# A change to a kernel

A Trainium2 kernel in raw Bass. Each change is traced through the code before it is run; then its result is given, and at the end why.

## The inputs

From the reference program:

~~~python
D_MODEL = 1024
BATCH = 1
SEQ = 1024
DEPTH = 1
D_PLE = 256
GLA_HEADS = 4
GLA_DK = 64
GLA_DV = 128
GLA_KEY = GLA_HEADS * GLA_DK
GLA_VAL = GLA_HEADS * GLA_DV
GLA_GATE_RANK = 16
GLA_GATE_NORM = 16.0
GLA_CHUNK = 64
POOL_WINDOWS = (2, 4, 8, 16)
POOL_GROUPS = len(POOL_WINDOWS)
POOL_WIDTH = D_MODEL - GLA_VAL
POOL_GC = POOL_WIDTH // POOL_GROUPS
D_MIX = GLA_VAL + POOL_WIDTH
D_IN = 2 * GLA_KEY + 2 * GLA_VAL + GLA_GATE_RANK + POOL_WIDTH
D_FF = ((8 * D_MODEL + 3 * 256 - 1) // (3 * 256)) * 256
EPS = 1e-6
kernel_name = "hybrid_gla_multiscale_pool_block"
_drawn_inputs = setup_inputs
def setup_inputs(seed: int = 0) -> dict:
    key = jax.random.key(seed)
    ks = jax.random.split(key, 20)
    f32 = jnp.float32
    def nrm(k, shape, fan_in):
        return jax.random.normal(k, shape, f32) * (fan_in ** -0.5)
    def gain(k, shape):
        return 1.0 + 0.02 * jax.random.normal(k, shape, f32)
    return {
        "x": jax.random.normal(ks[0], (BATCH, SEQ, D_MODEL), f32),
        "p": jax.random.normal(ks[1], (DEPTH, BATCH, SEQ, D_PLE), f32),
        "ln_mix": gain(ks[2], (DEPTH, D_MODEL)),
        "w_in": nrm(ks[3], (DEPTH, D_MODEL, D_IN), D_MODEL),
        "w_gate_lr": nrm(ks[4], (DEPTH, GLA_GATE_RANK, GLA_KEY), GLA_GATE_RANK),
        "b_gate": 0.1 * jax.random.normal(ks[5], (DEPTH, GLA_KEY), f32),
        "gla_norm": gain(ks[6], (DEPTH, GLA_DV)),
        "w_pool": nrm(ks[7], (DEPTH, POOL_GROUPS, POOL_GC, POOL_GC), POOL_GC),
        "pool_scale": gain(ks[8], (DEPTH, POOL_WIDTH)),
        "w_out": nrm(ks[9], (DEPTH, D_MIX, D_MODEL), D_MIX),
        "ln_ffn": gain(ks[10], (DEPTH, D_MODEL)),
        "w_ffn_gate": nrm(ks[11], (DEPTH, D_MODEL, D_FF), D_MODEL),
        "w_ffn_up": nrm(ks[12], (DEPTH, D_MODEL, D_FF), D_MODEL),
        "w_ffn_down": nrm(ks[13], (DEPTH, D_FF, D_MODEL), D_FF),
        "ln_ple": gain(ks[14], (DEPTH, D_MODEL)),
        "w_ple_gate": nrm(ks[15], (DEPTH, D_MODEL, D_MODEL), D_MODEL),
        "w_ple_proj": nrm(ks[16], (DEPTH, D_PLE, D_MODEL), D_PLE),
        "ln_final": gain(ks[17], (D_MODEL,)),
    }
def setup_inputs(seed=0):
    import zlib
    import numpy as np
    out = dict(_drawn_inputs(seed))
    spreads = {}
    factors = {'ln_mix': 3.132,
     'b_gate': 3.434,
     'gla_norm': 66.372,
     'pool_scale': 59.291,
     'ln_ffn': 13.971,
     'ln_ple': 200.0,
     'ln_final': 23.755,
     'w_ple_gate': 24.136,
     'p': 8.0,
     'w_ple_proj': 8.0}
    for name, (base, spread) in spreads.items():
        noise = np.random.default_rng([zlib.crc32(name.encode()), seed]).standard_normal(out[name].shape)
        drawn = base * np.exp(spread * noise) if base else spread * noise
        out[name] = __import__('jax').numpy.asarray(drawn.astype(out[name].dtype))
    for name, factor in factors.items():
        out[name] = (out[name] * factor).astype(out[name].dtype)
    return out
~~~

## The kernel

This version passes the check below. Parts that the changes do not touch are left out, as marked.

~~~python
from contextlib import ExitStack
import concourse.bass as bass
from concourse import mybir
F32 = mybir.dt.float32
F32R = mybir.dt.float32r
U32 = mybir.dt.uint32
ALU = mybir.AluOpType
ACT = mybir.ActivationFunctionType
P = 128
T = 1024
D = 1024
KT = D // P
TC = 512
NC = T // TC
# ... lines 15 to 22 left out
BW = 256
BT = BW // P
# ... lines 25 to 31 left out
NEAR = len(LEVELS) - 1
GROUPS = FF // BW
KB = 1024
OFF_V, OFF_G, OFF_LR = 2 * KEY, 2 * KEY + VAL, 2 * KEY + 2 * VAL
OFF_U = OFF_LR + RANK
Z_Q, Z_K, Z_U, Z_G = 0, 2, 8, 12
BLOCKS_IN = [(OFF_LR, 1), (KEY, 2), (0, 2), (OFF_U, 2), (OFF_U + BW, 2), (OFF_V, 2), (OFF_V + BW, 2), (OFF_G, 2),
# ... lines 39 to 44 stand in the diff
FILLS_AFTER[3, 1] = [("diag", 0)]
for _lev in range(NEAR):
    for _half in range(2):
        _at = (3 + (_lev + 1) // 2, 2 * ((_lev + 1) % 2) + 1)
        FILLS_AFTER[_at] = FILLS_AFTER.get(_at, []) + [(_lev, 2 * _half), (_lev, 2 * _half + 1)]
FILLS_AFTER[6, 2] = [("near", 0)]
for _j in range(4):
# ... lines 52 to 57 left out
NORM_FILLS = 2 * NC
FILL = {}
for _key in sorted(FILLS_AFTER):
    for _fill in FILLS_AFTER[_key]:
        FILL[_fill] = NORM_FILLS + len(FILL)
F_MIX_END = NORM_FILLS + len(FILL)
def const_rows():
    import numpy as np
    ident = np.eye(P, dtype=np.float32)
    tri = np.triu(np.ones((P, P), np.float32)) / 16.0
# ... lines 68 to 75 left out
    return np.ascontiguousarray(np.concatenate([ident, tri] + masks + [inv], axis=1))
def hybrid_block(nc, x_t, p_t, gains_in, w_in, w_gate_lr, b_gate, w_pool, w_out, w_ffn_gate, w_ffn_up,
                 w_ffn_down, w_ple_gate, w_ple_proj, consts, out):
    ctx = ExitStack()
    with ctx:
# ... lines 81 to 95 left out
        gu_hi = at("gu_hi", [P, BT, T], A0 + 48 * KB, F32R)
        gu_lo = at("gu_lo", [P, BT, T], A0 + 56 * KB, F32R)
# ... lines 98 to 101 left out
        end_hi = at("end_hi", [P, BT, T], A0 + 24 * KB, F32R)
        end_lo = at("end_lo", [P, BT, T], A0 + 32 * KB, F32R)
        ple_t = at("ple_t", [P, 2, TC], A0 + 48 * KB)
        g_raw = [at(f"g_raw{s}", [P, KT * BW], A0 + o * KB) for s, o in enumerate((0, 40))]
        g_hi = [at(f"g_hi{s}", [P, KT * BW], A0 + o * KB, F32R) for s, o in enumerate((8, 24))]
        g_lo = [at(f"g_lo{s}", [P, KT * BW], A0 + o * KB, F32R) for s, o in enumerate((16, 32))]
# ... lines 108 to 125 left out
        e_hi = at("e_hi", [P, KT, T], B0, F32R)
        e_lo = at("e_lo", [P, KT, T], B0 + 32 * KB, F32R)
# ... lines 128 to 134 left out
        w_raw = [at(f"w_raw{s}", [P, KT * BW], o) for s, o in enumerate(slot_at)]
# ... lines 136 to 162 left out
        rms_all = sm("rms_all", [P, T])
        ident = sm("ident", [P, P])
        ones = sm("ones", [P, P])
# ... lines 166 to 168 left out
        stat = sm("stat", [P, 4, KT])
# ... lines 170 to 182 left out
        gate_c = at("gate_c", [P, BT, T], squares_at)
        assert small[0] <= nc.sbuf_usable_end, small[0]
        pb = [ctx.enter_context(nc.psum_tensor(f"pb{i}", [P, TC], F32)) for i in range(8)]
        def sem(name):
            return ctx.enter_context(nc.semaphore(name))
        class Ring:
            def __init__(self, name, first):
                self.filled, self.drained, self.first = sem(name + "_filled"), sem(name + "_drained"), first
            def bank(self, n):
                return pb[self.first + n % 4]
            def claim(self, n):
                if not isinstance(n, int) or n >= 4:
                    nc.tensor.wait_ge(self.drained, n - 3)
# ... lines 196 to 199 left out
        F_NORM1, F_NORM2 = 0, F_MIX_END
        F_DOWN = F_NORM2 + 3
        F_NORM3 = F_DOWN + 16 * GROUPS
        F_NORM4 = F_NORM3 + NORM_FILLS
        proj, aux = Ring("proj", 0), Ring("aux", 4)
        BANK_X, BANK_W, BANK_Y, BANK_V = (proj.bank(U_OUT + 12 + j) for j in range(4))
        SWAPPED = (BANK_X, BANK_V), (BANK_V, BANK_X)
        OPEN_X, OPEN_W, OPEN_V = (BANK_X, BANK_V), (BANK_W, aux.bank(F_NORM2 + 3)), BANK_Y
        w_landed = [sem(f"w_landed{s}") for s in range(2)]
        w_hi_ready = [sem(f"w_hi_ready{s}") for s in range(2)]
        w_lo_ready = [sem(f"w_lo_ready{s}") for s in range(2)]
        a_landed, b_landed, d_landed = sem("a_landed"), sem("b_landed"), sem("d_landed")
        ent_hi, ent_lo, sum_done = sem("ent_hi"), sem("ent_lo"), sem("sum_done")
        prod_done, copy_done, c_done = sem("prod_done"), sem("copy_done"), sem("c_done")
        t1_diff, f12_ready, t_sum, t_hi, t_lo = sem("t1_diff"), sem("f12_ready"), sem("t_sum"), sem("t_hi"), sem("t_lo")
        gate_scaled, up_scaled = sem("gate_scaled"), sem("up_scaled")
        g_landed = [sem(f"g_landed{s}") for s in range(2)]
        g_hi_ready = [sem(f"g_hi_ready{s}") for s in range(2)]
        g_lo_ready = [sem(f"g_lo_ready{s}") for s in range(2)]
        pp_landed, pp_hi_ready, pp_lo_ready = sem("pp_landed"), sem("pp_hi_ready"), sem("pp_lo_ready")
        x_landed = [sem(f"x_landed{n}") for n in range(16)]
        small_landed, ident_landed, gate_w_landed, mixer_landed, p_landed = (
            sem("small_landed"), sem("ident_landed"), sem("gate_w_landed"), sem("mixer_landed"), sem("p_landed"))
        x_back, out_stored = [sem(f"x_back{k}") for k in range(KT)], sem("out_stored")
        ones_ready, gl_zero = sem("ones_ready"), sem("gl_zero")
        key_landed, key_hi, key_lo = [sem(f"key_landed{p}") for p in range(4)], sem("key_hi"), sem("key_lo")
        lr_zero, lr_landed, lr_ready = sem("lr_zero"), sem("lr_landed"), sem("lr_ready")
        x_hi_done, x_lo_done, x_sq, x_sum = sem("x_hi_done"), sem("x_lo_done"), sem("x_sq"), sem("x_sum")
        root_ready, recip_ready, diag_ready = sem("root_ready"), sem("recip_ready"), sem("diag_ready")
        soft_ready, log_ready, last_ready = sem("soft_ready"), sem("log_ready"), sem("last_ready")
        diff_ready, exp_ready, scaled_ready, exp_b_ready, q_ready = (
            sem("diff_ready"), sem("exp_ready"), sem("scaled_ready"), sem("exp_b_ready"), sem("q_ready"))
        qk_ready, diag_part, near_ready, near_part = (
            sem("qk_ready"), sem("diag_part"), sem("near_ready"), sem("near_part"))
        kv_step, silu_ready = sem("kv_step"), sem("silu_ready")
        window_step, window_ready, pooled_ready = sem("window_step"), sem("window_ready"), sem("pooled_ready")
        y_hi, y_lo = sem("y_hi"), sem("y_lo")
        o_squared, o_var, o_root, o_recip, o_scaled, o_hi, o_lo = (
            sem("o_squared"), sem("o_var"), sem("o_root"), sem("o_recip"), sem("o_scaled"), sem("o_hi"), sem("o_lo"))
        f_hi_done, f_lo_done, f_sq, f_sum = sem("f_hi_done"), sem("f_lo_done"), sem("f_sq"), sem("f_sum")
# ... lines 240 to 248 stand in the diff
        def out_tile(n):
            return (n % 2, n // 2) if n < 4 else (n // NC, n % NC)
        OUT_AT = {out_tile(n): n for n in range(16)}
        def pair_order(n, half):
            return 4 * (n // 2) + 2 * half + n % 2
        def ple_tile(n):
            return (n // NC, n % NC) if n < 12 else (6 + n % 2, (n - 12) // 2)
        def both(c):
            return slice(c * TC, (c + 1) * TC)
# ... lines 258 to 266 left out
        OPEN_AT = {key: e for e, key in enumerate(OPENING)}
# ... lines 268 to 282 left out
        def down_weights(e):
            return r_hi[e % RING][:].rearrange("p (k n) -> p k n", k=BT), r_lo[e % RING][:].rearrange("p (k n) -> p k n", k=BT)
# ... lines 285 to 289 left out
        def _(sp):
            def load(s, n, dst, src):
                if not (isinstance(n, int) and n == 0):
                    sp.wait_ge(w_lo_ready[s], n)
                sp.dma_start(dst, src).then_inc(w_landed[s], 16)
            def block_load(b):
                s, n = slot_of(b)
                if b == 3:
                    sp.wait_ge(key_lo, 4)
# ... lines 299 to 303 left out
            sp.dma_start(gains_all[:], gains_in).then_inc(small_landed, 16)
            for n in range(16):
                k, c = n % KT, n // KT
                sp.dma_start(h[:, k, both(c)], x_t[k][:, both(c)]).then_inc(x_landed[n], 16)
                if n in (0, 2, 4, 6):
                    piece = key_piece(n // 2)
                    sp.dma_start(w_raw[1][:, piece], w_in[:, BLOCK_AT[1] + piece.start:BLOCK_AT[1] + piece.stop]
                                 ).then_inc(key_landed[n // 2], 16)
                if n == 7:
                    sp.dma_start(lr_raw[:], w_in[:, BLOCK_AT[0]:BLOCK_AT[1]].rearrange("p (k n) -> p k n", k=KT)
                                 ).then_inc(lr_landed, 16)
                    sp.dma_start(ident[:], consts[:, 0:P]).then_inc(ident_landed, 16)
            block_load(2)
            sp.dma_start(tri[:], consts[:, P:2 * P]).then_inc(gate_w_landed, 16)
            sp.wait_ge(gl_zero, 1)
            for g in range(4):
                sp.dma_start(w_gl[32 * g:32 * g + RANK, :], w_gate_lr[0]).then_inc(gate_w_landed, 16)
            sp.dma_start(bias[:], b_gate.broadcast_to([P, KEY])).then_inc(gate_w_landed, 16)
            sp.wait_ge(x_sum, 16)
            nm = len(LEVELS) * P // 2
            sp.dma_start(masks[:], consts[:, 2 * P:2 * P + nm].rearrange("p (l n) -> p l n", n=P // 2)
                         ).then_inc(mixer_landed, 16)
            sp.dma_start(inv_t[:], consts[:, 2 * P + nm:]).then_inc(mixer_landed, 16)
            sp.dma_start(w_pl[:], w_pool[0].rearrange("g c d -> c g d")).then_inc(mixer_landed, 16)
            for b in range(3, NB + 2):
                block_load(b)
            def residual(k):
                sp.dma_start(h[:, k, :], x_t[k]).then_inc(x_back[k], 16)
            sp.wait_ge(aux.filled, FILL["o", 7] + 1)
            for k in range(KT // 2):
                residual(k)
            sp.wait_ge(o_scaled, 8)
            sp.wait_ge(aux.filled, F_MIX_END)
# ... lines 337 to 340 left out
            def matrix_half(w, i, half, dst, landed, free):
                sp.wait_ge(*free)
                sp.dma_start(dst[:], w[i][:, half * HK * BW:(half + 1) * HK * BW].rearrange("p (k n) -> p k n", k=HK)
                             ).then_inc(landed, 16)
            def down_half(i, half, free):
                sp.wait_ge(*free)
                sp.dma_start(raw_d[:], w_ffn_down[i].rearrange("p (k n) -> p k n", k=BT)[:, :, half * (D // 2):(half + 1) * (D // 2)]
# ... lines 348 to 350 left out
            sp.wait_ge(ent_lo, 3)
# ... lines 352 to 362 left out
            def gate_load(b):
                sp.dma_start(g_raw[b % 2][:], w_ple_gate[b]).then_inc(g_landed[b % 2], 16)
            def proj_load(b):
                sp.dma_start(pp_raw[:], w_ple_proj[b]).then_inc(pp_landed, 16)
            sp.wait_ge(prod_done, N_PROD)
            gate_load(0)
            gate_load(1)
            sp.wait_ge(ent_lo, END + 4)
            sp.dma_start(p_raw[:], p_t.rearrange("k p t -> p k t")).then_inc(p_landed, 16)
            proj_load(0)
            for b in range(1, 4):
                if b < 3:
                    sp.wait_ge(g_lo_ready[(b + 1) % 2], 1)
# ... lines 376 to 384 stand in the diff
        def _(pool):
            def lo_half(s, n, size):
                pool.wait_ge(w_hi_ready[s], n + 1)
                nc.gpsimd.tensor_tensor(w_lo[s][:, 0:size], w_raw[s][:, 0:size], w_hi[s][:, 0:size].bitcast(F32),
                                        ALU.subtract).then_inc(w_lo_ready[s], 1)
            nc.gpsimd.memset(ones[:], 1.0).then_inc(ones_ready, 1)
# ... lines 391 to 400 left out
            def windowed(g):
# ... lines 402 to 415 left out
                nc.gpsimd.tensor_tensor(head_t[:, 0:w], src[:, 0:w], inv_t[:, 0:w], ALU.mult).then_inc(window_ready, 1)
# ... lines 417 to 427 left out
            nc.gpsimd.tensor_tensor(lr_w[:, :, 0:RANK], lr_raw[:, :, 0:RANK],
                                    gains[:, 0, :].unsqueeze(2).broadcast_to([P, KT, RANK]), ALU.mult).then_inc(lr_ready, 1)
# ... lines 430 to 452 left out
            def matrix_lo(first, q, sums4, halves16, source=SOURCE, end=7):
                def lo(idx):
                    entry_lo(first, q + idx, source[idx])
                p11, _, p12, _, _, p22, p21 = source
# ... lines 457 to 482 left out
            def gate_lo(b):
                pool.wait_ge(g_hi_ready[b % 2], b // 2 + 1)
                nc.gpsimd.tensor_tensor(g_lo[b % 2][:], g_raw[b % 2][:], g_hi[b % 2][:].bitcast(F32), ALU.subtract
# ... lines 486 to 492 left out
            for k in range(PLE // P):
                pool.wait_ge(p_hi_done, k + 1)
                nc.gpsimd.tensor_tensor(p_lo[:, k, :], p_raw[:, k, :], p_hi[:, k, :].bitcast(F32), ALU.subtract
                                        ).then_inc(p_lo_done, 1)
            for n in range(16):
                total, sq = sums[:, both(n // KT)], squares[:, n % 2, :]
                pool.wait_ge(e_sq, n + 1)
                if n % KT == 0:
                    nc.gpsimd.tensor_copy(total, sq).then_inc(e_sum, 1)
                else:
                    pool.wait_ge(e_sum, n)
                    nc.gpsimd.tensor_tensor(total, total, sq, ALU.add).then_inc(e_sum, 1)
# ... lines 505 to 515 stand in the diff
                act.wait_ge(w_landed[s], n * 16 + 16)
                if used is not None:
                    act.wait_ge(*used)
                nc.scalar.copy(w_hi[s][:, 0:size], w_raw[s][:, 0:size]).then_inc(w_hi_ready[s], 1)
            def block_hi(b):
                s, n = slot_of(b)
                used = None
                if b >= 3:
# ... lines 524 to 530 stand in the diff
                nc.scalar.activation(hi[:, m, both(c)], h[:, m, both(c)], ACT.Copy,
                                     scale=gains[:, gain, m:m + 1]).then_inc(hi_sem, 1)
            def square(n, m, c, sq_sem, sum_sem):
                if n >= 2:
                    act.wait_ge(sum_sem, n - 1)
                nc.scalar.activation(squares[:, n % 2, :], h[:, m, both(c)], ACT.Square).then_inc(sq_sem, 1)
            act.wait_ge(ones_ready, 1)
            nc.scalar.activation(stat[:, 2, 0:1], ones[:, 0:1], ACT.Sqrt)
            act.wait_ge(small_landed, 16)
            for n in range(KT):
                act.wait_ge(x_landed[n], 16)
                hi_tile(n, 0, 0, a_hi, x_hi_done)
                if n % 2 == 0:
                    act.wait_ge(key_landed[n // 2], 16)
                    nc.scalar.copy(w_hi[1][:, key_piece(n // 2)], w_raw[1][:, key_piece(n // 2)]).then_inc(key_hi, 1)
            for n in range(KT):
                square(n, n, 0, x_sq, x_sum)
            for n in range(KT, 16):
                act.wait_ge(x_landed[n], 16)
                hi_tile(n - KT, 1, 0, a_hi, x_hi_done)
                if n == 12:
                    root(0, 0)
# ... lines 553 to 555 left out
            root(0, 1)
# ... lines 557 to 596 left out
            def o_root_of(c):
                act.wait_ge(o_var, c + 1)
                nc.scalar.activation(o_stat[:, 2, 16 * c:16 * c + 16], o_stat[:, 1, 16 * c:16 * c + 16], ACT.Sqrt
                                     ).then_inc(o_root, 1)
            def mix_hi_y(c):
                act.wait_ge(aux.drained, FILL["y", 7] + 1)
                act.wait_ge(proj.filled, u_in(8) + 2 * c + 2)
                nc.scalar.copy(mix_hi[:, HEADS:KT, both(c)], z[:, Z_U:Z_U + NG, both(c)]).then_inc(y_hi, 1)
            def mix_hi_o(c):
                for hd in range(HEADS):
                    act.wait_ge(aux.drained, FILL["ot", 4 * c + hd] + 1)
                    nc.scalar.copy(mix_hi[:, hd, both(c)], gated[:, hd, both(c)]).then_inc(o_hi, 1)
# ... lines 609 to 624 left out
            def entry_hi(q, src, *waits):
# ... lines 626 to 628 left out
                nc.scalar.copy(r_hi[q % RING][:].rearrange("p (k n) -> p k n", k=kts), src).then_inc(ent_hi, 1)
            def matrix_hi(q, idx, sums4, halves16, *waits, source=SOURCE):
                ready = [(a_landed, halves16 + 16), (sum_done, sums4 + 1), (b_landed, halves16 + 16), (sum_done, sums4 + 4),
                         (sum_done, sums4 + 3), (b_landed, halves16 + 16), (sum_done, sums4 + 2)][idx]
                entry_hi(q, source[idx], ready, *waits)
            def product_copy(idx, prods7, c4, up):
# ... lines 635 to 643 left out
                nc.scalar.copy(dst[:], bank[:]).then_inc(copy_done, 1)
# ... lines 645 to 647 left out
            def gu_high(g2, k, hi):
                act.wait_ge(gu_ready, g2 + (k + 1))
                nc.scalar.copy(hi[:, k, :], gate_c[:, k, :]).then_inc(gu_hi_ready, 1)
# ... lines 651 to 653 left out
            def opening_copy(p, dst, bank, *waits):
# ... lines 655 to 657 left out
                nc.scalar.copy(dst[:], bank[:]).then_inc(copy_done, 1)
            def sum_high(hi, raw, k, nth):
                act.wait_ge(t_sum, 3 * k + nth)
                nc.scalar.copy(hi[:, k, :], raw[:, k, :]).then_inc(t_hi, 1)
# ... lines 662 to 697 left out
            act.wait_ge(aux.drained, F_NORM2 + 1)
            nc.scalar.activation(stat[:, 1, :], stat[:, 0, :], ACT.Sqrt).then_inc(root_ready, 2)
            for k in range(HK):
                sum_high(t3_hi, t3_raw, k, 1)
            for p in range(5, 14):
# ... lines 703 to 713 left out
                if p == 12:
                    opening_copy(p, c_s1, OPEN_V, (c_done, 5))
                    for tile in range(BT):
                        gate_act(0, tile)
            def ffn_steps(d, last=False):
# ... lines 719 to 741 left out
                for k in range(18):
                    step_hi(k + 5)
                    if k == 0:
                        for tile in range(BT):
# ... lines 746 to 755 left out
            def gate_high(b, *used):
                act.wait_ge(g_landed[b % 2], 16 * (b // 2) + 16)
                act.wait_ge(*used)
                nc.scalar.copy(g_hi[b % 2][:], g_raw[b % 2][:]).then_inc(g_hi_ready[b % 2], 1)
            def proj_high(b, *used):
                act.wait_ge(pp_landed, 16 * b + 16)
                act.wait_ge(*used)
                nc.scalar.copy(pp_hi[:], pp_raw[:]).then_inc(pp_hi_ready, 1)
            for tile in range(BT):
# ... lines 765 to 768 left out
            act.wait_ge(aux.filled, F_NORM3 - 16)
            for k in range(PLE // P):
                nc.scalar.copy(p_hi[:, k, :], p_raw[:, k, :]).then_inc(p_hi_done, 1)
            for n in range(16):
                act.wait_ge(aux.drained, F_NORM3 - 16 + n + 1)
                hi_tile(n % KT, n // KT, 2, e_hi, e_hi_done)
                square(n, n % KT, n // KT, e_sq, e_sum)
            root(2, 0)
            gate_high(1, aux.filled, F_NORM3)
            root(2, 1)
            for pair in range(8):
                b, ns = pair // 2, (2 * pair, 2 * pair + 1)
                if pair % 2 == 0 and b > 0:
# ... lines 782 to 794 stand in the diff
                    square(n, m, c, y_sq, y_sum)
                    act.wait_ge(y_sq, n + 1)
# ... lines 797 to 802 stand in the diff
            def norm_var(f0, c):
                f = f0 + 2 * c
                dve.wait_ge(aux.filled, f + 1)
                V.tensor_scalar(stat[:, 0, 4 * c:4 * c + 4], aux.bank(f)[:, 0:4], 1.0 / D, EPS, ALU.mult, ALU.add
                                ).then_inc(aux.drained, 1)
            def norm_diag(norm, c):
                dve.wait_ge(root_ready, 2 * norm + c + 1)
                r = stat[:, 3, 4 * c:4 * c + 4]
                V.reciprocal(r, stat[:, 1, 4 * c:4 * c + 4]).then_inc(recip_ready, 1)
                dve.wait_ge(recip_ready, 2 * norm + c + 1)
                V.tensor_tensor(sums[:, both(c)].rearrange("p (t c) -> p t c", c=P),
                                ident[:].unsqueeze(1).broadcast_to([P, 4, P]),
                                r.unsqueeze(2).broadcast_to([P, 4, P]), ALU.mult).then_inc(diag_ready, 1)
            def norm_take(f0, c):
                f = f0 + 2 * c + 1
                dve.wait_ge(aux.filled, f + 1)
                V.tensor_copy(rms_all[:, both(c)], aux.bank(f)[:]).then_inc(aux.drained, 1)
            def norm_stats(f0, norm):
                for c in range(NC):
                    norm_var(f0, c)
                    norm_diag(norm, c)
                    norm_take(f0, c)
                dve.wait_ge(aux.drained, f0 + NORM_FILLS)
            def lo_tile(n, m, c, gain, hi, lo, hi_sem, lo_sem):
                dve.wait_ge(hi_sem, n + 1)
                V.scalar_tensor_tensor(out=lo[:, m, both(c)], in0=h[:, m, both(c)], scalar=gains[:, gain, m:m + 1],
                                       in1=hi[:, m, both(c)].bitcast(F32), op0=ALU.mult, op1=ALU.subtract
# ... lines 830 to 844 left out
            for n in range(KT, 16):
                dve.wait_ge(x_landed[n], 16)
                lo_tile(n, n - KT, 1, 0, a_hi, a_lo, x_hi_done, x_lo_done)
                if n == 11:
                    norm_var(F_NORM1, 0)
                if n == 12:
                    dve.wait_ge(ident_landed, 16)
                    norm_diag(0, 0)
            def lr_unit(u, c):
                dve.wait_ge(proj.filled, u + 1)
                V.tensor_tensor(lr[:, both(c)], proj.bank(u)[:], rms_all[:, both(c)], ALU.mult
                                ).then_inc(proj.drained, 1)
            def tile_unit(u, n, c):
                dve.wait_ge(proj.filled, u + 1)
                V.tensor_tensor(z[:, n, both(c)], proj.bank(u)[:], rms_all[:, both(c)], ALU.mult
                                ).then_inc(proj.drained, 1)
            def v_unit(b, j):
                u = u_in(b) + j
                dve.wait_ge(proj.filled, u + 1)
                V.tensor_tensor(v_tok[:, 2 * j:2 * j + 2, (b - 5) * BW:(b - 4) * BW],
                                proj.bank(u)[:].rearrange("p (t n) -> p t n", t=2),
                                stat[:, 3, 2 * j:2 * j + 2].unsqueeze(2).broadcast_to([P, 2, BW]), ALU.mult
                                ).then_inc(proj.drained, 1)
            for n in range(KT, 16):
                add_squares(n, n - KT, 1, x_sq, x_sum)
                if n == 9:
                    norm_take(F_NORM1, 0)
                    dve.wait_ge(aux.drained, F_NORM1 + 2)
# ... lines 873 to 876 left out
            norm_var(F_NORM1, 1)
            norm_diag(0, 1)
            norm_take(F_NORM1, 1)
            dve.wait_ge(aux.drained, F_NORM1 + 4)
# ... lines 881 to 889 left out
            def level_diff(lev):
                s = LEVELS[lev]
                left, right = halves(flat_b, s)
                ref = flat_b.rearrange("p (n s) -> p n s", s=2 * s)[:, :, s - 1:s].broadcast_to([P, KP * T // (2 * s), s])
# ... lines 894 to 896 left out
            def level_scale(lev):
# ... lines 898 to 900 left out
                V.tensor_tensor(o_left, o_left, halves(flat_k, s)[0], ALU.mult).then_inc(scaled_ready, 1)
                V.scalar_tensor_tensor(out=o_right, in0=halves(flat_q, s)[1], scalar=DK ** -0.5, in1=o_right,
                                       op0=ALU.mult, op1=ALU.mult).then_inc(scaled_ready, 1)
            def qk_product():
                V.scalar_tensor_tensor(out=scaled[:, 1, :], in0=flat_q, scalar=DK ** -0.5, in1=flat_k, op0=ALU.mult,
                                       op1=ALU.mult).then_inc(qk_ready, 1)
            def near_product():
                dve.wait_ge(scaled_ready, 2 * (NEAR + 1))
                left, right = halves(scaled[:, NEAR % 2, :], LEVELS[NEAR])
                V.tensor_tensor(left, left, right, ALU.mult).then_inc(near_ready, 1)
# ... lines 911 to 915 left out
            def k_scale():
                dve.wait_ge(exp_ready, len(LEVELS) + 1)
                V.tensor_tensor(flat_k, flat_k, scaled[:, 1, :], ALU.mult).then_inc(scaled_ready, 1)
# ... lines 919 to 997 left out
            def pooled(g):
                w = WINDOWS[g]
                dve.wait_ge(window_ready, g + 1)
                V.scalar_tensor_tensor(out=z[:, Z_U + g, w:T], in0=window[:, g % 2, w:T], scalar=1.0 / w,
                                       in1=z[:, Z_U + g, w:T], op0=ALU.mult, op1=ALU.subtract).then_inc(pooled_ready, 1)
                V.tensor_tensor(z[:, Z_U + g, 0:w], head_t[:, 0:w], z[:, Z_U + g, 0:w], ALU.subtract
                                ).then_inc(pooled_ready, 1)
            def o_var_of(c):
                dve.wait_ge(o_squared, 4 * c + 4)
                V.tensor_scalar(o_stat[:, 1, 16 * c:16 * c + 16], o_stat[:, 0, 16 * c:16 * c + 16], 1.0 / DV, EPS,
                                ALU.mult, ALU.add).then_inc(o_var, 1)
            def o_scale(c):
# ... lines 1010 to 1012 left out
                for f in range(4 * c, 4 * c + 4):
                    ov = o_tok[:, f % 2, 2 * (f // 2):2 * (f // 2) + 2, :, :].rearrange("p t a c -> p (t a) c")
                    V.tensor_tensor(ov, ov, o_stat[:, 1, 4 * f:4 * f + 4].unsqueeze(2).broadcast_to([P, 4, DV]),
                                    ALU.mult).then_inc(o_scaled, 1)
# ... lines 1017 to 1036 left out
            for b in range(3, NB):
                for j in range(4):
# ... lines 1039 to 1065 left out
                    if (b, j) == (7, 0):
                        dve.wait_ge(exp_b_ready, 1)
                        V.scalar_tensor_tensor(out=flat_q, in0=flat_q, scalar=DK ** -0.5, in1=scaled[:, 0, :],
                                               op0=ALU.mult, op1=ALU.mult).then_inc(q_ready, 1)
# ... lines 1070 to 1119 left out
            def gate_scale(g2, row):
                V.tensor_tensor(gate_c[:, row, :], gate_c[:, row, :], rms_all[:], ALU.mult).then_inc(gate_scaled, 1)
            def up_scale(g2, row, part=up_c):
                V.tensor_tensor(part[:], part[:], rms_all[:], ALU.mult).then_inc(up_scaled, 1)
            def up_gate(g2, row, part=up_c):
                dve.wait_ge(up_scaled, g2 + (row + 1))
                dve.wait_ge(gate_silu, g2 + (row + 1))
                V.tensor_tensor(gate_c[:, row, :], gate_c[:, row, :], part[:], ALU.mult).then_inc(gu_ready, 1)
# ... lines 1128 to 1159 left out
            dve.wait_ge(aux.filled, F_NORM2 + 1)
            V.tensor_scalar(stat[:, 0, :], aux.bank(F_NORM2)[:, 0:KT], 1.0 / D, EPS, ALU.mult, ALU.add).then_inc(aux.drained, 1)
# ... lines 1162 to 1167 left out
            V.reciprocal(stat[:, 3, :], stat[:, 1, :]).then_inc(recip_ready, 2)
            dve.wait_ge(recip_ready, 4)
            V.tensor_tensor(sums[:].rearrange("p (t c) -> p t c", c=P), ident[:].unsqueeze(1).broadcast_to([P, KT, P]),
                            stat[:, 3, :].unsqueeze(2).broadcast_to([P, KT, P]), ALU.mult).then_inc(diag_ready, 2)
            opening_tile(gate_c[:, 0, both(1)], 0, 4, 5, c_s2, OPEN_W[0])
            for c in range(NC):
                dve.wait_ge(aux.filled, F_NORM2 + 2 + c)
                V.tensor_copy(rms_all[:, both(c)], aux.bank(F_NORM2 + 1 + c)[:]).then_inc(aux.drained, 1)
# ... lines 1176 to 1185 left out
            for row, part in enumerate((up_c, up_c0)):
                up_scale(0, row, part)
            for row, part in enumerate((up_c, up_c0)):
                up_gate(0, row, part)
            dve.wait_ge(gu_ready, 2)
            def ffn_group(d, last=False):
                for k in range(BT):
# ... lines 1193 to 1210 left out
            def e_low(n):
                lo_tile(n, n % KT, n // KT, 2, e_hi, e_lo, e_hi_done, e_lo_done)
# ... lines 1213 to 1215 left out
                    e_low(n - 1)
            e_low(15)
            norm_var(F_NORM3, 0)
            norm_diag(2, 0)
            norm_take(F_NORM3, 0)
            norm_var(F_NORM3, 1)
# ... lines 1222 to 1227 stand in the diff
                        norm_take(F_NORM3, 1)
                        dve.wait_ge(aux.drained, F_NORM3 + 4)
                    u = U_PLE + pair_order(n, 0)
                    dve.wait_ge(proj.filled, u + 1)
# ... lines 1232 to 1241 stand in the diff
                    dve.wait_ge(proj.filled, u + 1)
                    dve.wait_ge(ple_sig, n + 1)
                    V.tensor_tensor(ple_t[:, n % 2, :], ple_t[:, n % 2, :], proj.bank(u)[:], ALU.mult
                                    ).then_inc(proj.drained, 1)
                    dve.wait_ge(proj.drained, u + 1)
                    V.tensor_tensor(h[:, m, both(c)], h[:, m, both(c)], ple_t[:, n % 2, :], ALU.add).then_inc(h_final, 1)
                for n in ns:
                    if n < 15:
                        add_squares(n, *ple_tile(n), y_sq, y_sum)
            norm_var(F_NORM4, 1)
            dve.wait_ge(root_ready, 8)
# ... lines 1253 to 1259 stand in the diff
            M = nc.tensor.matmul
            def split3(bank, w_h, w_l, x_h, x_l, start, stop):
                M(bank, w_h, x_h, start=start, stop=False)
                M(bank, w_h, x_l, start=False, stop=False)
                return M(bank, w_l, x_h, start=False, stop=stop)
            def unit(n, w_h, w_l, tiles, m, x_h, x_l, c, kts=KT, ready=None):
                wh = w_h[:, 0:kts * tiles * P].rearrange("p (k n) -> p k n", k=kts)
                wl = w_l[:, 0:kts * tiles * P].rearrange("p (k n) -> p k n", k=kts)
                cols = slice(m * P, (m + 1) * P)
                for k in range(kts):
                    if ready is not None:
                        ready(k)
                    i = split3(proj.bank(n)[:], wh[:, k, cols], wl[:, k, cols], x_h[:, k, both(c)], x_l[:, k, both(c)],
                               k == 0, k == kts - 1)
                i.then_inc(proj.filled, 1)
# ... lines 1275 to 1281 left out
            def token_sums(f0, c, ready):
                f = f0 + 2 * c
                pe.wait_ge(*ready)
                aux.claim(f)
                for t in range(4):
                    i = M(aux.bank(f)[:, t:t + 1], sums[:, (4 * c + t) * P:(4 * c + t + 1) * P], ones[:, 0:1],
                          start=True, stop=True)
                i.then_inc(aux.filled, 1)
            def spread_rms(f0, norm, c):
                pe.wait_ge(diag_ready, 2 * norm + c + 1)
                f = f0 + 2 * c + 1
                aux.claim(f)
                M(aux.bank(f)[:], ones[:], sums[:, both(c)], start=True, stop=True).then_inc(aux.filled, 1)
            def fill(kind, n):
# ... lines 1296 to 1314 left out
                aux.claim(f)
                bank = aux.bank(f)
                if kind == "gate":
                    for j in range(2):
                        t = 2 * n + j
                        i = M(bank[:, j * KEY:(j + 1) * KEY], lr[:, t * C:(t + 1) * C], w_gl[:], start=True, stop=True)
                elif kind == "dec":
                    for j in range(4):
                        i = M(bank[:, j * C:(j + 1) * C], soft[:, 4 * (n % 2) + j, (n // 2) * P:(n // 2 + 1) * P], tri[:],
                              start=True, stop=True)
                elif kind in ("diag", "near"):
                    sc = scaled[:, 1 if kind == "diag" else NEAR % 2, :].rearrange("p (a t c) -> p t a c", a=KP, c=C)
                    for j in range(NCH * KP):
                        i = M(bank[:, 2 * j:2 * j + 2], sc[:, j // KP, j % KP, :], head_ones[:], start=True, stop=True)
                elif kind == "kt":
                    for j in range(4):
                        t, a = 2 * n + j // 2, j % 2
                        i = nc.tensor.transpose(bank[:, j * P:(j + 1) * P], z[:, Z_K + a, t * C:(t + 1) * C], ident[:])
                elif kind == "kv":
                    for t in range(2 * n, min(2 * n + 2, NCH - 1)):
                        for a in range(KP):
                            for half in range(2):
                                col = ((t % 2) * KP + a) * DV
                                i = M(bank[half * DK:(half + 1) * DK, col:col + DV],
                                      k_tok[:, t, a * P + half * DK:a * P + (half + 1) * DK],
                                      v_tok[:, t, (2 * a + half) * DV:(2 * a + half + 1) * DV], start=True, stop=True)
                elif kind == "y":
                    g, c = n // NC, n % NC
                    i = M(bank[:], w_pl[:, g, :], z[:, Z_U + g, both(c)], start=True, stop=True)
                elif kind == "ot":
                    c, hd = n // HEADS, n % HEADS
                    for j in range(4):
                        i = nc.tensor.transpose(bank[:, j * P:(j + 1) * P], o_tok[:, hd % 2, 4 * c + j, hd // 2, :], ident[:])
# ... lines 1348 to 1427 left out
            for b in range(2, NB):
                s, n = slot_of(b)
                pe.wait_ge(w_lo_ready[s], n + 1)
                for j in range(4):
                    u = u_in(b) + j
                    proj.claim(u)
                    if b in (5, 6):
                        v_unit(u, s, j)
                    else:
                        m, c = in_tile(b, j)
                        unit(u, w_hi[s], w_lo[s], 2, m, a_hi, a_lo, c)
# ... lines 1439 to 1441 left out
            for b in range(4):
                s, n = slot_of(NB + b)
                pe.wait_ge(w_lo_ready[s], n + 1)
                for j in range(4):
                    u = U_OUT + 4 * b + j
                    proj.claim(u)
                    m, c = out_tile(4 * b + j)
                    unit(u, w_hi[s], w_lo[s], BT, m % 2, mix_hi, mix_lo, c, ready=mix_ready(c) if b == 0 and m == 0 else None)
                    if b == 0:
                        fills_after(NB, j)
            def product(idx, q, lo_wait, waits, bank, x_h, x_l, start, ready=None):
# ... lines 1453 to 1456 left out
                for k in range(HK):
                    if ready is not None:
                        pe.wait_ge(*ready(k))
                    M(bank[:], wh[:, k, :], x_h[:, k, :], start=start and k == 0, stop=False, skip_group_check=True)
                    M(bank[:], wh[:, k, :], x_l[:, k, :], start=False, stop=False, skip_group_check=True)
                    i = M(bank[:], wl[:, k, :], x_h[:, k, :], start=False, stop=k == HK - 1, skip_group_check=True)
# ... lines 1463 to 1472 left out
            def opening_matrices():
                hazards = {(0, 0): [(proj.drained, U_OUT + 13)], (0, 1): [(proj.drained, U_OUT + 14)],
                           (0, 2): [(proj.drained, U_OUT + 15)], (0, 3): [(copy_done, 2)],
                           (1, 0): [(proj.drained, U_OUT + 16)], (1, 1): [(aux.drained, F_NORM2)], (1, 2): [(c_done, 1)],
# ... lines 1477 to 1482 left out
                for e, (mat, idx) in enumerate(OPENING):
                    bank = [OPEN_X[mat], OPEN_W[mat], BANK_Y, OPEN_W[mat], OPEN_X[mat], OPEN_V, OPEN_X[mat]][idx]
                    product(idx, e, e + 1, hazards[mat, idx], bank, *operands[idx], idx in (0, 1, 2, 5), fed.get((mat, idx)))
                    if (mat, idx) == (1, 0):
                        pe.wait_ge(f_sum, 16)
                        aux.claim(F_NORM2)
                        for t in range(KT):
                            i = M(aux.bank(F_NORM2)[:, t:t + 1], sums[:, t * P:(t + 1) * P], ones[:, 0:1], start=True, stop=True)
                        i.then_inc(aux.filled, 1)
                    if (mat, idx) == (0, 6):
                        pe.wait_ge(diag_ready, 4)
                        for c in range(NC):
                            aux.claim(F_NORM2 + 1 + c)
                            M(aux.bank(F_NORM2 + 1 + c)[:], ones[:], sums[:, both(c)], start=True, stop=True
                              ).then_inc(aux.filled, 1)
            def down_unit(d, q, n, m, c, g_h, g_l):
# ... lines 1499 to 1501 left out
                for k in range(BT):
                    i = split3(aux.bank(F_DOWN + n)[:], wh[:, k, cols], wl[:, k, cols], g_h[:, k, both(c)], g_l[:, k, both(c)],
                               k == 0, k == BT - 1)
# ... lines 1505 to 1516 left out
                matrix(d * 18, D_FIRST + 9, d * 8 + 12, 1)
                down_half(d, 1)
            pe.wait_ge(gu_lo_ready, 2 * GROUPS)
            for n in range(16):
                m, c = n % KT, n // KT
                if c == 0 and m % 2 == 0:
# ... lines 1523 to 1528 stand in the diff
                pe.wait_ge(g_lo_ready[s], b // 2 + 1)
                for n in ns:
# ... lines 1531 to 1547 stand in the diff
                for n in ns:
                    m, c = ple_tile(n)
                    u = U_PLE + pair_order(n, 1)
                    proj.claim(u)
                    unit(u, pp_hi, pp_lo, BT, m % 2, p_hi, p_lo, c, kts=PLE // P)
# ... lines 1553 to 1560 stand in the diff
                M(aux.bank(f)[:, t:t + 1], sums[:, TC + t * P:TC + (t + 1) * P], ones[:, 0:1], start=True, stop=False)
# ... lines 1562 to 1568 stand in the diff
            i.then_inc(aux.filled, 1)
_INS = ['x_t', 'p_t', 'gains_in', 'w_in', 'w_gate_lr', 'b_gate', 'w_pool', 'w_out', 'w_ffn_gate', 'w_ffn_up', 'w_ffn_down',
        'w_ple_gate', 'w_ple_proj', 'consts']
_OUTS = [((KT, P, T), 'float32')]
def laid_out(inputs):
    import numpy as np
    a = {n: np.asarray(v) for n, v in inputs.items()}
    def block(w, c0, n):
        return w[:, c0:c0 + n].reshape(-1, P, n).transpose(1, 0, 2).reshape(P, -1)
    def column_blocks(w):
        return np.stack([block(w, c, BW) for c in range(0, w.shape[1], BW)])
    return {
# ... lines 1581 to 1589 left out
        'w_ffn_down': a['w_ffn_down'][0].reshape(GROUPS, BT, P, D).transpose(0, 2, 1, 3).reshape(GROUPS, P, BT * D),
# ... lines 1591 to 1594 left out
def kernel(**inputs):
# ... lines 1596 to 1606 left out
    for i, (shape, dtype) in enumerate(_OUTS):
# ... lines 1608 to 1613 left out
~~~

## The check

Each version is built for the chip and then run in the instruction-level simulator with its race detector on. The run must end, and the outputs must be finite and agree with the reference within bounds. A version can fail by a data race, a semaphore race, a deadlock, NaN or inf, wrong values, a read of memory that it has not written, or a refusal by the build. The simulator fills memory that was never written with NaN and refuses most reads of bytes that still belong to an earlier tile. The race detector takes semaphore waits and drains, with what follows from them, as order. Queue order serves between TensorE's matmuls and transposes, except in the row-tile case below; on another engine it does not order a compute instruction's write after an earlier compute instruction's read, whatever the distance. It also counts as data races, when nothing orders them, two engines on one PSUM bank and 32-partition quadrant, reads included; two matmuls from different row tiles of one tiling mode into one bank and quadrant; and two Pool instructions in which different Q7 cores both read or both write the same 16 partitions, the cores being counted from each operand's start partition. A wait on an engine's compute instruction covers its earlier compute instructions. Most reads of SBUF or PSUM bytes last written under another tensor's name are refused, padding included.

## Change 1, to the kernel above

~~~diff
--- before.py
+++ after.py
@@ -39,6 +39,7 @@
              (OFF_G + BW, 2)]
 NB = len(BLOCKS_IN)
 WARM = 12
+LAST_ONES = 14
 BLOCK_AT = [sum(KT * P * tiles for _, tiles in BLOCKS_IN[:b]) for b in range(NB + 1)]
 Z_OF = {2: Z_Q, 3: Z_U, 4: Z_U + 2, 7: Z_G, 8: Z_G + 2}
 FILLS_AFTER = {(2, 0): [("gate", n) for n in range(4)], (2, 3): [("dec", n) for n in range(4)]}
@@ -240,9 +241,9 @@
         gate_silu, gu_ready, gu_hi_ready, gu_lo_ready = (
             sem("gate_silu"), sem("gu_ready"), sem("gu_hi_ready"), sem("gu_lo_ready"))
         e_hi_done, e_lo_done, e_sq, e_sum = sem("e_hi_done"), sem("e_lo_done"), sem("e_sq"), sem("e_sum")
-        p_hi_done, p_lo_done, ple_sig, h_final, y_sq, y_sum, h_gained, y_first, y_second = (
+        p_hi_done, p_lo_done, ple_sig, h_final, y_sq, y_sum, h_gained, y_first, y_second, y_first_pool, y_second_pool, spread_copied = (
             sem("p_hi_done"), sem("p_lo_done"), sem("ple_sig"), sem("h_final"), sem("y_sq"), sem("y_sum"), sem("h_gained"),
-            sem("y_first"), sem("y_second"))
+            sem("y_first"), sem("y_second"), sem("y_first_pool"), sem("y_second_pool"), sem("spread_copied"))
         block = ctx.enter_context(nc.Block())
         def in_tile(b, j):
             return (j % 2, j // 2) if b == NB - 1 else (j // 2, j % 2)
@@ -376,9 +377,12 @@
                     gate_load(b + 1)
                 sp.wait_ge(pp_lo_ready, b)
                 proj_load(b)
-            for c, normed in enumerate((y_first, y_second)):
-                for k in range(KT):
-                    sp.wait_ge(normed, k + 1)
+            for k in (0, 4, 1, 2, 5, 3, 6, 7):
+                sp.wait_ge(*((y_first, k + 1) if k < 4 else (y_first_pool, k - 3)))
+                sp.dma_start(out[k][:, both(0)], h[:, k, both(0)]).then_inc(out_stored, 16)
+            for c, normed in ((1, y_second),):
+                for k in (0, 1, 2, 3, 6, 4, 5, 7):
+                    sp.wait_ge(*((normed, k + 1) if k < 6 else (y_second_pool, k - 5)))
                     sp.dma_start(out[k][:, both(c)], h[:, k, both(c)]).then_inc(out_stored, 16)
             sp.wait_ge(out_stored, 16 * NC * KT)
         @block.gpsimd
@@ -505,11 +509,16 @@
             for b in range(1, 4):
                 gate_lo(b)
                 proj_lo(b)
-            pool.wait_ge(aux.drained, F_NORM4 + 2)
             pool.wait_ge(h_gained, 14)
-            for m in range(KT):
+            pool.wait_ge(spread_copied, 1)
+            for m in range(4, KT):
                 nc.gpsimd.tensor_tensor(h[:, m, both(0)], h[:, m, both(0)], rms_all[:, both(0)], ALU.mult
-                                        ).then_inc(y_first, 1)
+                                        ).then_inc(y_first_pool, 1)
+            pool.wait_ge(h_gained, 16)
+            pool.wait_ge(spread_copied, 2)
+            for m in range(6, KT):
+                nc.gpsimd.tensor_tensor(h[:, m, both(1)], h[:, m, both(1)], rms_all[:, both(1)], ALU.mult
+                                        ).then_inc(y_second_pool, 1)
         @block.scalar
         def _(act):
             def hi_weights(s, n, size, used=None):
@@ -524,7 +533,7 @@
                     used = (proj.filled, {3: 5}.get(b, u_in(b - 1) if b < NB + 2 else U_OUT + 4 * (b - NB - 1)))
                 hi_weights(s, n, KT * (P * BLOCKS_IN[b][1] if b < NB else BW), used)
             def root(norm, c):
-                act.wait_ge(aux.drained, (F_NORM1, F_NORM2, F_NORM3, F_NORM4)[norm] + 2 * c + 1)
+                act.wait_ge(aux.drained, (F_NORM1, F_NORM2, F_NORM3, F_NORM4 - c)[norm] + 2 * c + 1)
                 nc.scalar.activation(stat[:, 1, 4 * c:4 * c + 4], stat[:, 0, 4 * c:4 * c + 4], ACT.Sqrt
                                      ).then_inc(root_ready, 1)
             def hi_tile(m, c, gain, hi, hi_sem):
@@ -782,13 +791,18 @@
                     proj_high(b, proj.filled, U_PLE + 8 * b)
                     if b < 3:
                         gate_high(b + 1, proj.filled, U_PLE + 8 * b - 2)
+                if pair == 7:
+                    nc.scalar.activation(stat[:, 2, 1:2], ones[:, 0:1], ACT.Sqrt)
+                    root(3, 0)
+                    nc.scalar.activation(stat[:, 2, 2:3], ones[:, 0:1], ACT.Sigmoid)
                 for n in ns:
+                    if n == 15:
+                        act.wait_ge(aux.filled, F_NORM4 + 2)
+                        nc.scalar.copy(rms_all[:, both(0)], aux.bank(F_NORM4 + 1)[:]).then_inc(spread_copied, 1)
                     act.wait_ge(proj.drained, U_PLE + pair_order(n, 0) + 1)
                     nc.scalar.activation(ple_t[:, n % 2, :], ple_t[:, n % 2, :], ACT.Sigmoid).then_inc(ple_sig, 1)
-                    if n == 14:
-                        root(3, 0)
                 if pair == 7:
-                    nc.scalar.activation(stat[:, 2, 0:1], stat[:, 0, 0:1], ACT.Sqrt)
+                    nc.scalar.activation(stat[:, 2, 3:4], ones[:, 0:1], ACT.Sqrt)
                 for n in ns:
                     m, c = ple_tile(n)
                     act.wait_ge(h_final, n + 1)
@@ -797,6 +811,8 @@
                     nc.scalar.activation(h[:, m, both(c)], h[:, m, both(c)], ACT.Copy, scale=gains[:, 3, m:m + 1]
                                          ).then_inc(h_gained, 1)
             root(3, 1)
+            act.wait_ge(aux.filled, F_NORM4 + NORM_FILLS)
+            nc.scalar.copy(rms_all[:, both(1)], aux.bank(F_NORM4 + 3)[:]).then_inc(spread_copied, 1)
         @block.vector
         def _(dve):
             V = nc.vector
@@ -1222,6 +1238,9 @@
             dve.wait_ge(aux.drained, F_NORM3 + 3)
             for pair in range(8):
                 ns = (2 * pair, 2 * pair + 1)
+                if pair == 7:
+                    norm_var(F_NORM4, 0)
+                    norm_diag(3, 0)
                 for n in ns:
                     if n == 1:
                         norm_diag(2, 1)
@@ -1232,10 +1251,11 @@
                     V.tensor_tensor(ple_t[:, n % 2, :], proj.bank(u)[:], rms_all[:, both(ple_tile(n)[1])], ALU.mult
                                     ).then_inc(proj.drained, 1)
                     if n == 14:
-                        norm_var(F_NORM4, 0)
-                        norm_diag(3, 0)
-                if pair == 7:
-                    norm_take(F_NORM4, 0)
+                        dve.wait_ge(aux.filled, F_NORM4 + 2)
+                        dve.wait_ge(h_gained, 14)
+                        for m in range(4):
+                            i = V.tensor_tensor(h[:, m, both(0)], h[:, m, both(0)], aux.bank(F_NORM4 + 1)[:], ALU.mult
+                                                ).then_inc(y_first, 1)
                 for n in ns:
                     m, c = ple_tile(n)
                     u = U_PLE + pair_order(n, 1)
@@ -1253,7 +1273,7 @@
             V.reciprocal(stat[:, 3, 4:8], stat[:, 1, 4:8]).then_inc(recip_ready, 1)
             dve.wait_ge(aux.filled, F_NORM4 + NORM_FILLS)
             dve.wait_ge(h_gained, 16)
-            for m in range(KT):
+            for m in range(6):
                 V.tensor_tensor(h[:, m, both(1)], h[:, m, both(1)], aux.bank(F_NORM4 + 3)[:], ALU.mult).then_inc(y_second, 1)
         @block.tensor
         def _(pe):
@@ -1523,6 +1543,12 @@
                     pe.wait_ge(ent_lo, END + m // 2 + 1)
                 down_unit(GROUPS - 1, END + m // 2, n, m, c, end_hi, end_lo)
             pe.wait_ge(c_done, N_C)
+            def last_sums(k):
+                if k == 5:
+                    token_sums(F_NORM4, 0, (y_sum, 14))
+            def last_spread(k):
+                if k == 3:
+                    spread_rms(F_NORM4, 3, 0)
             for pair in range(8):
                 b, ns = pair // 2, (2 * pair, 2 * pair + 1)
                 s = b % 2
@@ -1531,17 +1557,19 @@
                     m, c = ple_tile(n)
                     u = U_PLE + pair_order(n, 0)
                     proj.claim(u)
-                    unit(u, g_hi[s], g_lo[s], BT, m % 2, e_hi, e_lo, c,
-                         ready=(lambda k: pe.wait_ge(e_lo_done, KT * n + k + 1)) if n < 2 else None)
+                    ready = None
+                    if n < 2:
+                        ready = lambda k: pe.wait_ge(e_lo_done, KT * n + k + 1)
+                    if n == 14:
+                        ready = last_sums
+                    if n == 15:
+                        ready = last_spread
+                    unit(u, g_hi[s], g_lo[s], BT, m % 2, e_hi, e_lo, c, ready=ready)
                     if n == 0:
                         token_sums(F_NORM3, 0, (e_sum, 8))
                     if n == 1:
                         spread_rms(F_NORM3, 2, 0)
                         token_sums(F_NORM3, 1, (e_sum, 16))
-                    if n == 14:
-                        token_sums(F_NORM4, 0, (y_sum, 14))
-                    if n == 15:
-                        spread_rms(F_NORM4, 3, 0)
                 pe.wait_ge(pp_lo_ready, b + 1)
                 if pair == 0:
                     pe.wait_ge(p_lo_done, PLE // P)
@@ -1553,8 +1581,11 @@
                 if pair == 0:
                     spread_rms(F_NORM3, 2, 1)
             f = F_NORM4 + 2
+            aux.claim(f + 1)
+            for _ in range(LAST_ONES):
+                M(aux.bank(f + 1)[:, 0:P], ones[:], ones[:], start=True, stop=True)
             pe.wait_ge(y_sum, 15)
-            aux.claim(f)
+            pe.wait_ge(aux.drained, F_NORM4)
             pe.wait_ge(y_sq, 16)
             for t in range(4):
                 cols = slice(t * P, (t + 1) * P)
@@ -1562,7 +1593,6 @@
                 i = M(aux.bank(f)[:, t:t + 1], squares[:, 1, cols], ones[:, 0:1], start=False, stop=True)
             i.then_inc(aux.filled, 1)
             pe.wait_ge(recip_ready, 8)
-            aux.claim(f + 1)
             for t in range(4):
                 i = M(aux.bank(f + 1)[:, t * P:(t + 1) * P], stat[:, 3, 4 + t:5 + t].broadcast_to([P, P]), ident[:],
                       start=True, stop=True)
~~~

### Trace

1. The hunks in order.
   - `LAST_ONES = 14` is a new constant.
   - Three new semaphores: `y_first_pool`, `y_second_pool`, `spread_copied`.
   - SP stores now wait on four counters instead of two.
   - Pool scales `h[:, 4:8, both(0)]` and `h[:, 6:8, both(1)]` from `rms_all`.
   - `root` uses `F_NORM4 - c` for norm 3.
   - ACT moves `root(3, 0)` to the head of pair 7, adds dummy activations into `stat[:, 2, 1:4]`, and copies `aux.bank(F_NORM4 + 1)` and `aux.bank(F_NORM4 + 3)` into `rms_all`.
   - DVE moves `norm_var` and `norm_diag` to the head of pair 7, drops `norm_take(F_NORM4, 0)`, and multiplies four h tiles straight from `aux.bank(F_NORM4 + 1)`. The final loop shrinks to 6 tiles.
   - PE interleaves `token_sums` at k=5 of unit 14 and `spread_rms` at k=3 of unit 15, then runs 14 matmuls of ones into `aux.bank(f + 1)` with an earlier claim.

2. `aux.drained` counts. The old `norm_take` added one; the new readers of bank F_NORM4+1 add none. `norm_var(F_NORM4, 0)` brings the counter to F_NORM4+1, and `norm_var(F_NORM4, 1)` to F_NORM4+2. `root(3, 0)` waits for F_NORM4+1, and `root(3, 1)` waits for (F_NORM4-1)+2+1 = F_NORM4+2. For norms 0 to 2 the tuple is unchanged. The counts agree, and the removed Pool wait for F_NORM4+2 is replaced by `spread_copied`.

3. Claims on PE. `claim(F_NORM4 + 3)` waits for drained F_NORM4, which covers fill F_NORM4-1, the last user of that bank. `pe.wait_ge(aux.drained, F_NORM4)` covers fill F_NORM4-2 for bank F_NORM4+2. The ones matmuls and the later transposed broadcasts into bank F_NORM4+3 are all on TensorE, and the later ones start with `start=True`, so the ones values are overwritten. `ones` was written long before.

4. Does pair 7 deadlock? PE unit 14 has u = U_PLE+28, and its claim asks for U_PLE+25, which is drained in pair 6. At k=5 it waits for `y_sum` 14, from squares n=0..13, all finished by ACT and DVE in pair 6. That gives `aux.filled` F_NORM4+1, which frees DVE `norm_var`, then ACT `root(3, 0)`, then `norm_diag`. PE unit 15 (u = U_PLE+29) claims at U_PLE+26, also met in pair 6. At k=3 it waits for `diag_ready` 7, which DVE gives before it touches unit 14. DVE then drains unit 14 and waits for filled F_NORM4+2, which comes from k=3 of unit 15. No cycle appears.

5. Contents of `sums`. `ple_tile(12)` is (6, 0), 13 is (7, 0), 14 is (6, 1), 15 is (7, 1). So half 0 is complete at `y_sum` 14, and `norm_diag(3, 0)` rewrites `sums[:, both(0)]` only after the token sums were filled. Squares 14 and 15 belong to half 1. The matmuls inside an open proj group use a different bank, so the has_written bits of that group survive.

6. Tiles of h. Half 0 is gained at `h_gained` 14, since ACT works in order of n. DVE takes m=0..3 and Pool takes m=4..7. For half 1 DVE takes 0..5 and Pool 6..7, after `h_gained` 16. The sets are disjoint. SP: k=0..3 wait for `y_first` k+1, k=4..7 for `y_first_pool` 1..4; in half 1 k=6 and 7 wait for `y_second_pool` 1 and 2. All 16 stores have a matching increment.

7. Does the ACT write of `rms_all[:, both(0)]` hit an open DVE read? The last reader of that half is the n=13 multiply. ACT has waited for `proj.drained` of unit 14 before its n=15 branch, which covers it. Half 1 is last read by the n=15 multiply, which ACT also waited for. Closed.

8. Are the two readers of `aux.bank(F_NORM4 + 1)` ordered? DVE, at n=14, after its `proj.drained` increment: `dve.wait_ge(aux.filled, F_NORM4 + 2)`, `dve.wait_ge(h_gained, 14)`, then four `V.tensor_tensor(... aux.bank(F_NORM4 + 1)[:], ALU.mult)`. ACT, at n=15: `act.wait_ge(aux.filled, F_NORM4 + 2)`, then `nc.scalar.copy(rms_all[:, both(0)], aux.bank(F_NORM4 + 1)[:])`. The wait that would order ACT after the four DVE reads, `act.wait_ge(proj.drained, U_PLE + pair_order(15, 0) + 1)` = U_PLE+30, stands after the copy. ACT's preceding wait is for U_PLE+29, whose increment DVE gives before the four reads.

9. Could another edge order them? `h_gained` 14 is given by ACT in pair 6, before the copy, so it does not put the copy first. `spread_copied` is waited for only by Pool. PE's spread comes before both readers. Neither `y_first` nor any other counter from the four multiplies reaches ACT before the copy. Both engines are released by the same fill and read all 128 partitions of one bank. The Trainium skill's PSUM page says ScalarE and VectorE accesses to one bank and quadrant collide, reads against reads included.

10. Same question for `aux.bank(F_NORM4 + 3)`. ACT: `act.wait_ge(aux.filled, F_NORM4 + NORM_FILLS)`, then a copy. DVE: the same threshold plus `h_gained` 16, then six multiplies reading the bank. `h_gained` 16 precedes `root(3, 1)` on ACT, so it is already met. Both start on one increment, with nothing between them: a second unordered pair.

11. Remaining operands. Pool reads only SBUF, and its inputs and output span the same partitions. The dummy activations write `stat[:, 2, 1:4]` columns; row 2 has no printed reader. `PSUM` reads by ACT and DVE are legal in fp32, and each DVE multiply has only one PSUM input.

12. Weighing: counts, claims, tile splits and the values carried all hold, and no wait cycle exists. The two bank pairs of steps 8 to 10 have no order on any schedule, the first being met in pair 7 and the second at the tail. The forecast is a race report for a PSUM bank shared by ScalarE and VectorE reads, first at `aux.bank(F_NORM4 + 1)`.

Verdict before the run: it fails with a data race (chance of passing: 4 in 100).

### Result

The version failed with a data race.

~~~text
PsumBankConflict: PSUM bank conflict (core 0): DVE READ(pb6) and the earlier Activation READ(pb6) both use PSUM bank 6, partitions 0-31, and nothing orders them: the earlier instruction is Activation instruction #585 and engine DVE is only synchronized with Activation instructions through #582.
Prior Instruction I-1599 : ACT TensorCopy wait:S[aux_filled]>=255 out=[dt.float32@rms_all_140_set:[[1024, 128], [1, 512]]] in=[dt.float32@pb6_set:[[512, 128], [1, 512]]]  update:S[spread_copied]++1
Current Instruction I-2782 : DVE TensorTensor wait:S[h_gained]>=14 out=[dt.float32@h_102_set:[[8192, 128], [1, 512]]] in=[dt.float32@h_102_set:[[8192, 128], [1, 512]], dt.float32@pb6_set:[[512, 128], [1, 512]]] op=AluOpType.mult  update:S[y_first]++1
~~~

## Trying a fix

Step 8 found this fault: Activation #585 is the n=15 copy (`aux_filled` 255 = F_NORM4+2), I-2782 is DVE's first `y_first` multiply, and pb6 is `aux.bank(F_NORM4 + 1)`. Each bank needs one reader before the other; step 10's tail pair needs the same cure.

~~~diff
--- before.py
+++ after.py
@@ -799,4 +799,5 @@
                     if n == 15:
                         act.wait_ge(aux.filled, F_NORM4 + 2)
+                        act.wait_ge(y_first, 4)
                         nc.scalar.copy(rms_all[:, both(0)], aux.bank(F_NORM4 + 1)[:]).then_inc(spread_copied, 1)
                     act.wait_ge(proj.drained, U_PLE + pair_order(n, 0) + 1)
@@ -1274,4 +1275,5 @@
             dve.wait_ge(aux.filled, F_NORM4 + NORM_FILLS)
             dve.wait_ge(h_gained, 16)
+            dve.wait_ge(spread_copied, 2)
             for m in range(6):
                 V.tensor_tensor(h[:, m, both(1)], h[:, m, both(1)], aux.bank(F_NORM4 + 3)[:], ALU.mult).then_inc(y_second, 1)
~~~

The fourth `y_first` increment puts all four DVE reads of pb6 before ACT's copy; those multiplies need only `aux.filled` 255 and `h_gained` 14, both given without that copy. At the tail, `spread_copied` 2 puts ACT's copy before six DVE multiplies, and the copy needs nothing from them. Neither wait closes a cycle, and no count changes. The remaining risk is a later fault at the tail, such as in the ones matmuls or Pool's scaling, which the first report hid. Chance of passing: 90 in 100.

The patched version passed the check.

The run confirms that the report on pb6 is gone and that no later fault at the tail shows; it was not run on a chip. The patch cures the fault: each bank's two readers now stand in a fixed order. It gives up the overlap of those reads, and Pool's first-half scaling, which waits for `spread_copied` 1, now follows DVE's four multiplies. No run tested the tail's wait alone.

## Why change 1 failed

The deciding rule is in the check above and on the Trainium skill's PSUM page: two engines on one bank and quadrant need an order, reads included. Before the change DVE alone read these two fills, F_NORM4+1 and F_NORM4+3, through `norm_take` and the final multiplies.

A chip would be harmed wherever the reads overlap: the page gives status 1004 and mostly wrong data for colliding readers. Not run on a chip.

The trace in hindsight. The forecast before the first run was right, and steps 8 and 9 decided it: the same pair, the same bank and the same missing edge as in the message. The second pair, found in step 10, is not named by the message. The code shows it unordered, and the patched version orders it by `dve.wait_ge(spread_copied, 2)`; no run showed that pair as a fault of its own.

To carry over. When a change makes two engines access one PSUM bank and 32-partition quadrant, as where ScalarE copies a bank that VectorE also reads, look for a wait that puts one access after the other. A shared wait on the fill, or a counter that an engine raises before its own access, gives no such order.
